# A change to a kernel

A Trainium2 kernel in Tile. Each change is traced through the code before it is run; then its result is given, and at the end why.

## The inputs

From the reference program:

~~~python
D_MODEL = 1024
BATCH = 1
SEQ = 256
DEPTH = 2
HEAD_DIM = 64
ROPE_DIM = HEAD_DIM // 4
ROPE_THETA = 500000.0
Q_BLOCK = 128
FOX_HEADS = D_MODEL // (2 * HEAD_DIM)
NSA_HEADS = D_MODEL // (2 * HEAD_DIM)
NSA_KV_GROUPS = 2
NSA_HPG = NSA_HEADS // NSA_KV_GROUPS
CMP_BLOCK = 32
CMP_STRIDE = 16
CMP_HIDDEN = 2 * HEAD_DIM
SLC_BLOCK = 64
SLC_TOPK = 16
WINDOW = 512
DIFF_HEADS = D_MODEL // (2 * HEAD_DIM)
MEM_TOKENS = 256
MEM_HEADS = 4
D_FF = 256 * math.ceil(8 * D_MODEL / 3 / 256)
N_EVEN = (DEPTH + 1) // 2
N_ODD = DEPTH // 2
RMS_EPS = 1e-6
FOX_W = FOX_HEADS * HEAD_DIM
NSA_W = NSA_HEADS * HEAD_DIM
NSA_KV_W = NSA_KV_GROUPS * HEAD_DIM
EVEN_SPLITS = (FOX_W, FOX_W, FOX_W, FOX_HEADS, NSA_W) + (NSA_KV_W,) * 6 + (3 * NSA_HEADS,)
EVEN_IN = sum(EVEN_SPLITS)
MIX_W = FOX_W + NSA_W
DIFF_QK_W = DIFF_HEADS * 2 * HEAD_DIM
DIFF_V_W = DIFF_HEADS * 2 * HEAD_DIM
ODD_IN = 2 * DIFF_QK_W + DIFF_V_W
MEM_W = MEM_HEADS * HEAD_DIM
GRID_W = 64
EPS = 1e-6
NA_HEADS = 8
def setup_inputs(seed=0):
    out = dict(first_inputs(seed))
    for name, value in second_inputs(seed + 1).items():
        if name != "x":
            out[name + "_2"] = value
    return out
def setup_inputs(seed=0):
    import zlib
    import numpy as np
    out = dict(_drawn_inputs(seed))
    spreads = {}
    factors = {'ev_cmp_pos_k': 8.0,
     'ev_cmp_pos_v': 3.152,
     'od_subln_g': 4.622,
     'ffn1_norm_2': 4.678,
     'na_q_norm_2': 8.0,
     'na_k_norm_2': 8.0,
     'na_rpb_2': 26.411,
     'gla_gf_bias_2': 55.808,
     'gla_gb_bias_2': 57.512,
     'gla_out_norm_2': 7.679,
     'mla_cq_norm_2': 8.0,
     'mla_ckv_norm_2': 6.295,
     'mla_q_norm_2': 8.0,
     'mla_k_norm_2': 8.0,
     'ffn2_norm_2': 4.799,
     'gla_gf_up_2': 8.0,
     'gla_gb_up_2': 8.0}
    for name, (base, spread) in spreads.items():
        noise = np.random.default_rng([zlib.crc32(name.encode()), seed]).standard_normal(out[name].shape)
        drawn = base * np.exp(spread * noise) if base else spread * noise
        out[name] = __import__('jax').numpy.asarray(drawn.astype(out[name].dtype))
    for name, factor in factors.items():
        out[name] = (out[name] * factor).astype(out[name].dtype)
    return out
~~~

## The kernel

This version passes the check below. Parts that the changes do not touch are left out, as marked.

~~~python
import functools
import itertools
import math
from contextlib import ExitStack, contextmanager
import numpy as np
import concourse.bass as bass
import concourse.tile as tile
from concourse import bacc, mybir
from concourse.bass_utils import run_bass_kernel_spmd
from concourse.masks import make_identity
F32 = mybir.dt.float32
F32R = mybir.dt.float32r
# ... lines 13 to 27 left out
HEAD, TAIL = 4, 6
AHEAD = 8
POINTS = "0123456789abc"
HOLD = {
    "even": "0115556666669abb",
    "odd": "346888899999aabb",
    "mix": "----------------",
    "mem0": "---125667889abcc",
# ... lines 36 to 42 stand in the diff
    out = []
    for n0 in range(0, N, nn):
        for k0 in range(0, K // 128, kk):
            for k in range(k0, k0 + kk, PIECE // nn):
# ... lines 47 to 62 left out
def pack_even(w, wo):
    c = np.cumsum([0, 512, 512, 512, 8, 512, 128, 128, 128, 128, 128, 128, 24])
    fq, fk, fv, fl, nq, kc, vc, ks, vs, kw, vw, gl = [w[:, c[i]:c[i + 1]] for i in range(12)]
# ... lines 66 to 81 left out
def pack_mix(w):
    c = np.cumsum([0, 512, 512, 512, 256, 256, 512, 512, 16, 16, 256, 256, 64, 3072])
    nq, nk, nv, gq, gk, gv, gr, gf, gb, cq, ckv, kr, gt = [w[:, c[i]:c[i + 1]] for i in range(13)]
# ... lines 85 to 87 left out
    return np.concatenate(out), np.concatenate([b for i in (0, 1, 2) for b in blocks(gt[:, i * D:(i + 1) * D], 8, 512)])
# ... lines 89 to 99 left out
def pack_rpb(rpb):
    tok = np.arange(256)
    r, c = tok // 64, tok % 64
    c0 = np.clip(c - 8, 0, 48)
    ok = (c[None, :] >= c0[:, None]) & (c[None, :] < c0[:, None] + 16)
    dr = np.broadcast_to(r[None, :] - r[:, None] + 7, (256, 256))
# ... lines 106 to 112 stand in the diff
    g["mem"] = a["mem"][0]
    g["pos"] = np.ascontiguousarray(a["positions"][0].reshape(2, 128).T)
    inv = (500000.0 ** (-np.arange(8) / 8.0)).astype(np.float32)
    g["inv"] = np.ascontiguousarray(np.broadcast_to(np.concatenate([inv, inv]), (128, 16)))
# ... lines 117 to 133 left out
    half = 32
# ... lines 135 to 138 left out
    for l in range(2):
# ... lines 140 to 145 left out
        cols = [np.concatenate([naq, naq]), np.concatenate([nak, nak]), a["gla_out_norm_2"][l]]
# ... lines 147 to 154 left out
        br = []
# ... lines 156 to 160 left out
class Net:
    def __init__(self, ctx, tc, ins, out):
        self.tc, self.nc, self.ins, self.out = tc, tc.nc, ins, out
        p = lambda name, bufs, **kw: ctx.enter_context(tc.tile_pool(name=name, bufs=bufs, **kw))
        self.const = p("const", 1)
        self.wraw = p("wraw", 4)
        self.slots = p("slots", 5)
        self.act = p("act", 2)
        self.small = p("small", 20)
        self.ps = p("ps", 4, space=PSUM)
# ... lines 171 to 190 left out
    def point(self, act, dve):
        self.points.append((act, dve))
    def hold_next(self, name, points):
        self.hold = [points[POINTS.index(c)] if c != "-" else () for c in HOLD[name]]
    def tile(self, shape, dt, tag, bufs=None):
        if tag == "half-":
            tag, bufs = "half", BUFS["half"][0]
        elif tag in BUFS:
            n = BUFS[tag]
            bufs = n[bool(self.side)]
            tag += self.side if tag not in ("P", "PT") else ""
        return self.act.tile(shape, dt, name=self.name(tag), tag=tag, bufs=bufs)
    def c(self, shape, name, dt=F32):
        n = math.prod(shape[1:]) * (2 if dt == BF else 4)
        self.const_bytes += -(-n // 32) * 32
        return self.const.tile(shape, dt, name=name)
    def sm(self, n=1):
        return self.small.tile([128, 16], F32, name=self.name("sm"), tag="sm" + self.side)[:, :n]
    def bank(self, tag):
# ... lines 210 to 227 stand in the diff
        n = k * 256
# ... lines 229 to 242 left out
        for _ in range(2):
# ... lines 244 to 258 left out
        self.identb = c([128, 128], "identb", BF)
# ... lines 260 to 265 left out
        cm = self.tile([128, 128], F32, "half")
        nc.gpsimd.memset(cm, 0.0)
        self.sel(cm, [[-1, 128]], 0, 1, NEG)
        self.causal = c([128, 128], "causal", BF)
        nc.vector.tensor_copy(self.causal, cm)
    def sel(self, dst, pat, base, mult, fill=0.0):
        self.nc.gpsimd.affine_select(dst, dst, pattern=pat, compare_op=ALU.is_ge, fill=fill, base=base,
                                     channel_multiplier=mult)
    def rows(self, dst, src, off=0, queue=None):
        n = dst.shape[-1]
        (queue or self.nc.gpsimd).dma_start(dst, bass.AP(tensor=src.tensor, offset=src.offset + off, ap=[[0, 128], [1, n]]))
    def gain(self, name, i, queue=None):
        g = self.u(i)
        self.rows(g, self.ins[name], queue=queue)
# ... lines 280 to 287 left out
        raw = self.wraw.tile([128, PIECE], F32, name=self.name("raw"), tag="raw")
        self.nc.sync.dma_start(raw[:, :n], bass.AP(tensor=src.tensor, offset=src.offset + off, ap=[[n, 128], [1, n]]))
        st[1] = off + 128 * n
# ... lines 291 to 294 left out
        for k0 in range(0, kk, per):
# ... lines 296 to 307 left out
    def split(self, hi, lo, src, scale=1.0):
# ... lines 309 to 316 left out
        mm = self.nc.tensor.matmul
        mm(out, a[0], b[0], start=first, stop=False)
        mm(out, a[0], b[1], start=False, stop=False)
        mm(out, a[1], b[0], start=False, stop=last)
    def mmx(self, out, w, k, first, last):
        mm = self.nc.tensor.matmul
# ... lines 323 to 327 left out
    def evac(self, dst, src, scale=1.0):
        self.flip ^= 1
        if self.flip or not isinstance(scale, float):
            a = self.nc.scalar.activation(dst, src, AF.Copy, scale=scale)
        elif scale == 1.0:
            a = self.nc.vector.tensor_copy(dst, src)
        else:
            a = self.nc.vector.tensor_scalar(dst, src, scale, None, op0=ALU.mult)
        self.last_evac = a.ins
    def rsq(self, parts, n=1):
# ... lines 338 to 347 left out
        junk = self.tile([128, 512], F32, "xn")
# ... lines 349 to 353 left out
        junk = self.tile([128, 512], F32, "xn")
# ... lines 355 to 357 left out
    def transposes(self, src, m):
        v = self.bank("t" if self.side else "u").rearrange("p (k n) -> p k n", k=4)
        for j in range(m):
            self.nc.tensor.transpose(v[:, j], src[:, j * 128:(j + 1) * 128], self.identf)
        return v[:, :m]
    def transpose_split(self, xT, src, t, k0, scale=1.0):
# ... lines 364 to 367 left out
    def prenorm(self, xT, t, g, src=None, later=False):
# ... lines 369 to 374 left out
            xn = self.tile([128, 512], F32, "xn")
# ... lines 376 to 388 left out
            yn = self.tile([128, 512], F32, "xn")
# ... lines 390 to 408 left out
    def projT(self, st, xT, evac):
        w = self.chunk(st, KT, 256)
        for c in range(2):
            ps = self.bank("a")[:, :256]
            for i in range(KT):
                self.mm3(ps, self.cut(w[i], c * 128, 128), (xT[0][:, i], xT[1][:, i]), i == 0, i == KT - 1)
            evac(c, ps)
# ... lines 416 to 431 left out
    def ffn(self, st, xT, finish):
# ... lines 433 to 437 left out
        tq = lambda t: slice(t * 128, (t + 1) * 128)
        hpair = lambda: [self.tile([128, 2, 256], F32R, n) for n in ("P", "PT")]
        def swiglu(g, u):
            sg, hh = (self.tile([128, 256], F32, "half") for _ in range(2))
# ... lines 442 to 445 left out
        def down(t, f, w, hT, hs=range(2)):
# ... lines 447 to 457 left out
                v = self.tile([128, 256], F32, "half")
# ... lines 459 to 466 left out
        hs = [hpair() for _ in range(HEAD // 2)]
# ... lines 468 to 489 left out
        hs = [hpair() for _ in range(TAIL // 2)]
# ... lines 491 to 498 left out
    def softmax(self, S, bias=None):
        nc = self.nc
        n, w = S.shape[1], S.shape[2]
        P = self.tile([128, 512], F32, "P")
        P = P[:, :n * w].rearrange("p (n w) -> p n w", n=n)
        if bias is not None:
            nc.sync.dma_start(P, bias)
        nm, su, r = self.sm(n), self.sm(n), self.sm(n)
        if bias is None:
            nc.vector.reduce_max(nm, S, axis=AX.X, negate=True)
            src = S
        else:
            m = self.sm(n)
            for i in range(n):
                nc.vector.tensor_tensor_reduce(P[:, i], S[:, i], P[:, i], 1.0, -3e38, ALU.add, ALU.max,
                                               m[:, i:i + 1])
            nc.vector.tensor_scalar(nm, m, -1.0, None, op0=ALU.mult)
            src = P
        for i in range(n):
            a = nc.scalar.activation(P[:, i], src[:, i], AF.Exp, bias=nm[:, i:i + 1], accum_out=su[:, i:i + 1])
        self.exp = a.ins
        nc.vector.reciprocal(r, su)
        return P, r
    def scaled(self, P, r):
        for i in range(P.shape[1]):
            d = self.nc.vector.tensor_scalar(P[:, i], P[:, i], r[:, i:i + 1], None, op0=ALU.mult)
        self.point(self.exp, d.ins)
    def probsT(self, P):
        m = P.shape[-1] // 128
        ps = self.transposes(P, m)
        PT = self.tile([128, 4, 128], F32, "PT")
        self.evac(PT[:, :m], ps)
        if self.points:
# ... lines 532 to 565 stand in the diff
        nc.sync.dma_start(pi, self.ins["pos"])
        nc.vector.tensor_copy(pf, pi)
        inv = c([128, 16], "inv")
        nc.sync.dma_start(inv, self.ins["inv"])
# ... lines 570 to 572 left out
        r1 = two - h1
# ... lines 574 to 576 left out
        for dst, shift in ((self.ss, 0.0), (self.cc, 0.25)):
# ... lines 578 to 593 left out
        a, b = (self.tile([128, 8, 16], F32, "half")[:, :nh] for _ in range(2))
# ... lines 595 to 600 left out
    def even_consts(self):
        nc, c = self.nc, self.c
        ps = self.tile([128, 4, 128], F32, "tok")
# ... lines 604 to 623 left out
        z = self.tile([128, 512], F32, "xn")
# ... lines 625 to 629 left out
        self.lfm = c([128, 2, 2, 8], "lfm")
# ... lines 631 to 633 left out
        for s in "kv":
            self.c2[s], self.cp[s] = c([128, 64], "c2" + s), c([128, 16], "cp" + s)
            nc.sync.dma_start(self.c2[s], self.ins["c2" + s])
            nc.sync.dma_start(self.cp[s], self.ins["cp" + s])
    def even(self, xT, finish, filler):
        nc = self.nc
        mm = nc.tensor.matmul
# ... lines 641 to 653 stand in the diff
            tk = self.tile([128, 512], F32, "tok")
            self.rope(hd(tk), hd(ps), t, 8)
            self.evac(qT2[:, :, t * 128:(t + 1) * 128], self.transposes(tk, 4), 0.125)
        self.proj(st, xT, KT, (512, evq))
        with self.chain():
            self.compress(kk, v5)
            fl, fa = (self.tile([128, 2, 8], F32, n, 1) for n in ("fl", "fa"))
            gt = self.tile([128, 2, 32], F32, "gt", 1)[:, :, :24]
            for t in range(2):
                nc.vector.tensor_add(fl[:, t], kk[t][:, 384:392], self.fb)
                nc.scalar.activation(gt[:, t], kk[t][:, 392:416], AF.Tanh, scale=0.5)
            nc.vector.tensor_scalar(gt, gt, 1.0, 0.5, op0=ALU.add, op1=ALU.mult)
            nc.scalar.activation(fa, fl, AF.Abs)
# ... lines 667 to 674 stand in the diff
                mm(cps[0:8, i, 128:256], self.lfm[:, 0, i], self.ones, start=True, stop=False)
                mm(cps[0:8, i, 128:256], self.lfm[:, 1, i], self.triu, start=False, stop=True)
            self.split(self.cE[0][0:8], self.cE[1][0:8], cps[0:8], -1.0)
            oT = self.pair(0, KT)
            for t in range(2):
                S = self.bank("s")[:, :128].rearrange("p (n w) -> p n w", w=16)
# ... lines 681 to 686 left out
                P = self.tile([128, 8, 16], F32, "half")
# ... lines 688 to 694 left out
                PcT = self.probsT(self.flat(P))
                O = self.bank("o").rearrange("p (k n) -> p k n", k=4)
                for u in self.causal_units():
# ... lines 698 to 711 stand in the diff
                            mm(o, self.vcbd[:, 2 * p + h], PcT[:, 0], start=True, stop=False)
# ... lines 713 to 725 stand in the diff
        def bias(o, p, w):
            for e in self.cE:
                mm(o, self.pairsel[:, p], e[:, :, :w], start=False, stop=False)
        with self.chain():
# ... lines 730 to 746 stand in the diff
        filler()
        self.projy(self.stream("ev_out"), oT, KT, finish)
    def compress(self, kk, v5):
        nc = self.nc
        mm = nc.tensor.matmul
        kd = self.q4(3)
        for t in range(2):
            dup = self.tile([128, 512], F32, "tok")
# ... lines 755 to 774 left out
        x, u = (self.tile([128, 256], F32, "half")[0:64] for _ in range(2))
# ... lines 776 to 779 left out
        nc.scalar.activation(u, u, AF.Tanh, scale=math.sqrt(2.0 / math.pi))
# ... lines 781 to 785 left out
        gv = self.tile([128, 4, 32], F32, "half")
# ... lines 787 to 800 left out
        lp = self.tile([128, 256], F32, "half")
        self.rows(lp, self.ins["lam"], queue=nc.sync)
        pr = self.tile([128, 2, 64], F32, "half")
# ... lines 804 to 810 left out
        self.lamc = c([128, 1], "lamc")
# ... lines 812 to 816 left out
    def odd(self, xT, finish, filler):
        nc = self.nc
        mm = nc.tensor.matmul
        self.mode("ring")
        st = self.stream("od_in")
# ... lines 822 to 824 left out
        def norm(O, t, half):
            of = O.rearrange("p k n -> p (k n)")
            r = self.rsq([self.ssqh(of, 4, 128)], 4)
            on = self.tile([128, 512], F32, "tok")
            nc.vector.tensor_mul(on.rearrange("p (k n) -> p k n", k=4), O,
# ... lines 830 to 841 stand in the diff
                self.evac(qT[:, :, t * 128:(t + 1) * 128], self.transposes(tk, 4), 0.125)
            V = self.v2(2 * half + 1)
# ... lines 844 to 864 stand in the diff
                        f()
# ... lines 866 to 872 stand in the diff
                        late.append(functools.partial(norm, O, t, half))
                        if half == 1 and i == 2:
                            late.pop()()
        filler()
        self.projy(self.stream("od_out"), oT, KT, finish)
# ... lines 878 to 887 stand in the diff
        ms = self.ins["mem"].rearrange("(t p) d -> t p d", t=2)
# ... lines 889 to 892 left out
        for t in range(2):
            self.prenorm(mT, 0, g, self.u(u[t]))
            ps = self.bank("a")
            for i in range(KT):
                self.mm3(ps, (mT[0][:, i], mT[1][:, i]), w[i], i == 0, i == KT - 1)
# ... lines 898 to 906 stand in the diff
        wq = self.chunk(self.stream(f"memq{l}"), KT, 256)
        self.gains()
        wo = self.chunk(self.stream(f"memo{l}"), 2, 1024)
# ... lines 910 to 916 stand in the diff
                self.evac(tk, ps, self.factor[t])
# ... lines 918 to 933 stand in the diff
                    for i in range(2):
                        self.mm3(y[n], (oT[0][:, i, tq(t)], oT[1][:, i, tq(t)]), self.cut(wo[i], n * 512, 512), i == 0,
                                 i == 1)
            self.point(*finish(t, y))
# ... lines 938 to 942 left out
        self.tri = c([128, 4, 128], "tri")
        nc.gpsimd.memset(self.tri, 1.0)
        for i, (step, base) in enumerate(((1, 0), (-1, -1), (-1, 0), (1, -1))):
# ... lines 946 to 956 left out
    def mix_loads(self, l):
        nc = self.nc
        self.cols = self.tile([128, 9], F32, "cols", 2)
# ... lines 960 to 963 left out
        rg = self.tile([128, 2, 64], F32, "rg", 1)
# ... lines 965 to 976 left out
    def na_qk(self, ps):
        nc = self.nc
        r = self.rsq([self.ssqh(ps, 8, 64)], 8)
        tk = self.tile([128, 512], F32, "tok")
        nc.vector.tensor_mul(tk.rearrange("p (h d) -> p h d", h=8), ps.rearrange("p (h d) -> p h d", h=8),
                             r[:, :, None].to_broadcast([128, 8, 64]))
        return self.transposes(tk, 4)
    def mix(self, l, xT, finish):
        nc = self.nc
        mm = nc.tensor.matmul
        self.mode("ring")
# ... lines 988 to 1006 stand in the diff
        def latent(t, ps, k0, c0):
            r = self.rsq([self.ssq(ps[:, :256], 256)])
            tk = self.tile([128, 256], F32, "half")
# ... lines 1010 to 1013 left out
        def ev1(t, ps):
            self.evac(kr[:, t], ps[:, 256:320])
            self.evac(gl[:, t], ps[:, 320:352])
            latent(t, ps, 0, 3)
# ... lines 1018 to 1024 stand in the diff
            def ev(n):
                def f(t, ps):
                    G[n, t] = self.tile([128, 512], F32, "tok")
# ... lines 1028 to 1043 left out
        steps, gla = self.gla_proj(st, xT, gl)
        y = [yna, None, None]
        todo = list(range(4))
        for c in MIX:
            if c == "M":
                with self.chain():
                    mla = self.mla_proj(l, cT, kr)
# ... lines 1051 to 1059 left out
            elif c == "b":
                self.proj(br, y[n // 2], 4, (512, branch(n // 2, G, n % 2, False)))
            else:
                steps[c]()
# ... lines 1064 to 1084 stand in the diff
    def rot(self, dst, x, i, t, n):
        nc = self.nc
        a = self.tile([128, 4, 64], F32, "half-")[:, :n]
# ... lines 1088 to 1094 left out
    def mla_proj(self, l, cT, kr):
        nc = self.nc
        mm = nc.tensor.matmul
        tq = lambda t: slice(t * 128, (t + 1) * 128)
        cols = self.cols
        cq = (cT[0][:, 0:2], cT[1][:, 0:2])
# ... lines 1101 to 1107 stand in the diff
        bc = lambda r, d: r[:, :, None].to_broadcast([128, 4, d])
        def nope(dst, t, ps, r, gcol):
            tk = self.tile([128, 512], F32, "tok")
# ... lines 1111 to 1116 left out
        for t in range(2):
            ps = self.bank("s")
            mul(ps, t, ckv, w, 0, 512)
            kk = self.sm(4)
            nc.vector.tensor_scalar(kk, self.ssqh(ps, 4, 192), self.ssq(kr[:, t], 192), None, op0=ALU.add)
            r = self.rsq([kk], 4)
            nope(knT, t, ps, r, cols[:, 8:9])
            kro = self.tile([128, 1, 64], F32, "kro", 2)
# ... lines 1125 to 1131 stand in the diff
        w = self.chunk(st, 2, 768)
        for t in range(2):
            ps, pr = self.bank("s"), self.bank("s")[:, :256]
# ... lines 1135 to 1137 left out
            nope(qnT, t, ps, r, cols[:, 7:8])
            qx = self.tile([128, 4, 64], F32, "half-")
            nc.vector.tensor_mul(qx, h4(pr), bc(r, 64))
# ... lines 1141 to 1166 stand in the diff
        nc = self.nc
# ... lines 1168 to 1174 stand in the diff
                nc.tensor.transpose(ps[0:32, 0:128], gl[:, t], self.identf)
                self.evac(self.gT[0:32, tq(t)], ps[0:32, 0:128])
            la = self.v2(4)
# ... lines 1178 to 1183 left out
            nc.scalar.activation(la, la, AF.Ln, bias=1.0)
            nc.vector.tensor_sub(ls, ls, la)
        def evqk(t, ps):
# ... lines 1187 to 1204 stand in the diff
        h42 = lambda a: a.rearrange("p (h e d) -> p h e d", h=4, e=2)
        dps = self.bank("u")[:, :16].rearrange("p (h c) -> p h c", h=4)
# ... lines 1207 to 1210 left out
        nc.scalar.activation(dec, dps, AF.Exp, scale=1.0 / 16.0)
        qeT = self.q4(4)
        S = self.u(0, 2).rearrange("p (h c v) -> p h c v", h=4, c=4)
# ... lines 1214 to 1216 left out
        def step(r, h, c, prev, u):
            nc.vector.scalar_tensor_tensor(S[r, h, c], S[r, h, prev], dec[r, h, prev:prev + 1], u, op0=ALU.mult,
                                           op1=ALU.add)
        for t in range(2):
# ... lines 1221 to 1225 left out
            for i in range(3):
                E = self.tile([128, 512], F32, "tok")
                nc.scalar.activation(E, eb if i == 2 else cb, AF.Exp, scale=-1.0 / 16.0 if i == 1 else 1.0 / 16.0)
                c = 0 if i == 0 else 256
                v = qk[:, t, c:c + 256].rearrange("p (h d) -> p h d", h=4)[:, :, None, :].to_broadcast([128, 4, 2, 64])
                nc.vector.tensor_mul(h42(E), h42(E), v)
# ... lines 1232 to 1271 stand in the diff
                for i in range(2):
                    o = O[i * 64:i * 64 + 64, h]
# ... lines 1274 to 1277 left out
            tk = self.tile([128, 512], F32, "tok")
# ... lines 1279 to 1283 left out
    def run(self, stages):
        nc = self.nc
# ... lines 1286 to 1293 stand in the diff
            nxt = {}
            def gains():
                v = {"even": 6, "odd": 6, "mem": 2}.get(kind, 0)
# ... lines 1297 to 1349 left out
for _l in range(2):
    STAGES += [("ffn", f"f1{_l}", f"f1n{_l}", 0.5), ("mix", _l, f"mn{_l}", 1.0), ("ffn", f"f2{_l}", f"f2n{_l}", 0.5)]
def build(tc, ins, out, stages=None):
# ... lines 1353 to 1359 stand in the diff
    with tile.TileContext(nc, schedule_with_timeline_sim=True) as tc:
        build(tc, ins, out)
    r = run_bass_kernel_spmd(nc, [arrays], core_ids=[0])
    return r.results[0]["out_0_dram"].reshape(1, 256, D)
~~~

## The check

Each version is built for the chip and then run in the instruction-level simulator with its race detector on. The run must end, and the outputs must be finite and agree with the reference within bounds. A version can fail by a data race, a semaphore race, a deadlock, NaN or inf, wrong values, a read of memory that it has not written, or a refusal by the build. The simulator fills memory that was never written with NaN and refuses most reads of bytes that still belong to an earlier tile. Tile gives a tile its slot at its first write; tiles of one tag take their slots in the order in which the code first writes them, while other ready work may be reordered; a deadlock over slots is found when the kernel is built. The race detector takes semaphore waits and drains, with what follows from them, as order. Queue order serves between TensorE's matmuls and transposes, except in the row-tile case below; on another engine it does not order a compute instruction's write after an earlier compute instruction's read, whatever the distance. It also counts as data races, when nothing orders them, two engines on one PSUM bank and 32-partition quadrant, reads included; two matmuls from different row tiles of one tiling mode into one bank and quadrant; and two Pool instructions in which different Q7 cores both read or both write the same 16 partitions, the cores being counted from each operand's start partition. A wait on an engine's compute instruction covers its earlier compute instructions. Most reads of SBUF or PSUM bytes last written under another tensor's name are refused, padding included.

## Change 1, to the kernel above

~~~diff
--- before.py
+++ after.py
@@ -36,7 +36,7 @@
     "mem1": "1235566779abbbcc",
 }
 MIX = "lqvrgBbgbMAgbgb"
-BUFS = {"tok": (3, 2), "half": (3, 2), "xn": (2, 1), "P": (3, 3), "PT": (3, 3)}
+BUFS = {"tok": (3, 2), "half": (3, 2), "xn": (2, 1), "P": (4, 4), "PT": (5, 5)}
 H8 = (0, 4, 1, 5, 2, 6, 3, 7)
 def blocks(w, kk, nn):
     K, N = w.shape
@@ -106,7 +106,7 @@
     dc = np.where(ok, c[None, :] - c[:, None] + 15, 31)
     padded = np.full((8, 15, 32), NEG, np.float32)
     padded[:, :, :31] = rpb
-    return np.ascontiguousarray(padded[:, dr, dc].reshape(4, 2, 2, 128, 256).transpose(0, 2, 3, 1, 4))
+    return np.ascontiguousarray(padded[:, dr, dc].reshape(2, 2, 2, 2, 128, 256).transpose(0, 3, 2, 4, 1, 5))
 def lay_out(a):
     g = {}
     g["x"] = a["x"][0]
@@ -210,18 +210,14 @@
         return self.ps.tile([128, 512], F32, name=self.name("ps_" + tag), tag=tag, bufs=1 if tag in "tu" else 2)
     def slot(self, tag, dt):
         return self.slots.tile([128, 2048], dt, name=self.name(tag), tag=tag, bufs=RING if tag == "ring" else SLOTS)
-    def begin(self, na, nr, nk=()):
+    def begin(self, na, nr):
         nc = self.nc
         self.A = [self.slot("slot", F32) for _ in range(na)]
         self.R = [self.slot("slot", F32R) for _ in range(nr)]
-        self.K = [self.slot("slot", F32).rearrange("p (a b n) -> p a b n", a=4, b=2) for _ in nk]
         for a in self.A:
             nc.gpsimd.memset(a[:, 0:1], 0.0)
         for r in self.R:
             nc.vector.tensor_copy(r[:, 0:1], self.zero)
-        for k, n in zip(self.K, nk):
-            nc.gpsimd.memset(k[0:64, :n, 1], 0.0)
-            nc.gpsimd.memset(k[64:128, :n, 0], 0.0)
     def u(self, i, n=1):
         return self.A[i // 2][:, i % 2 * 1024:(i % 2 + n) * 1024]
     def pair(self, i, k):
@@ -532,34 +528,46 @@
             act, dve = self.points[-1]
             self.point(*((self.last_evac, dve) if self.flip else (act, self.last_evac)))
         return PT
+    def probs(self, Ss, biases=(None, None)):
+        PTs = []
+        for S, bias in zip(Ss, biases):
+            P, r = self.softmax(S, bias)
+            self.scaled(P, r)
+            PTs.append(self.probsT(self.flat(P)))
+        return PTs
     def flat(self, P):
         return P.rearrange("p n w -> p (n w)")
     def q4(self, i):
         return self.u(i).rearrange("p (k n) -> p k n", k=4)
     def v2(self, i):
         return self.u(i).rearrange("p (t n) -> p t n", t=2)
-    def kpair(self, kb, k0, v, t):
-        m = v.shape[1]
-        s = slice(t * 128, t * 128 + v.shape[2])
-        for i in range(2):
-            h = slice(i * 64, (i + 1) * 64)
-            self.evac(kb[h, k0:k0 + m, i, s], v[h])
     def causal_units(self):
-        return [(0, 128, (0, 1)), (0, 128, (2, 3))] + [(1, 256, (p,)) for p in range(4)]
-    def score_unit(self, unit, qT, kb, extra=None, mask=True):
+        return [(0, 128, (0, 1, 2, 3)), (1, 256, (0, 1)), (1, 256, (2, 3))]
+    def score_unit(self, unit, qT, kT, extra=None, mask=True):
         mm = self.nc.tensor.matmul
         t, w, prs = unit
-        S = self.bank("s").rearrange("p (n w) -> p n w", w=w)
+        n = len(prs)
+        S = [self.bank("s")[:, :n * w].rearrange("p (n w) -> p n w", w=w) for _ in range(2)]
         q = slice(t * 128, (t + 1) * 128)
         for i, p in enumerate(prs):
-            o = S[:, 2 * i:2 * i + 2]
-            mm(o, qT[:, p, q], kb(p)[:, :, :w], start=True, stop=not mask)
+            for h in range(2):
+                r = slice(h * 64, h * 64 + 64)
+                mm(S[h][:, i], qT[r, p, q], kT(p)[r, :w], start=i == 0 or not mask, stop=not mask)
+        for h in range(2):
             if extra:
-                extra(o, p, w)
+                for i in range(0, n, 2):
+                    extra(S[h][:, i:i + 2], prs[i] + h, w)
             if mask:
-                mm(o[:, :, w - 128:], self.identb, self.causal[:, None, :].to_broadcast([128, 2, 128]), start=False,
+                mm(S[h][:, :, w - 128:], self.identb, self.causal[:, None, :].to_broadcast([128, n, 128]), start=False,
                    stop=True)
-        return S[:, :2 * len(prs)]
+        return S
+    def weigh(self, O, V, PTs, prs, nb, c0=0):
+        for i, p in enumerate(prs):
+            for h in range(2):
+                for b in range(nb):
+                    c = c0 + p * 128 + h * 64
+                    self.nc.tensor.matmul(O[h * 64:h * 64 + 64, p], V[:, b, c:c + 64], PTs[h][:, i * nb + b], start=b == 0,
+                                          stop=b == nb - 1)
     def rope_consts(self):
         nc, c = self.nc, self.c
         pi, pf = c([128, 2], "pos_i", I32), c([128, 2], "pos_f")
@@ -641,13 +649,13 @@
         self.mode("ring")
         st = self.stream("ev_in")
         hd = lambda a: a.rearrange("p (h d) -> p h d", d=64)
-        kb2, kb = self.K
+        kT, kT2 = self.q4(8), self.u(9)[:, :512].rearrange("p (b n) -> p b n", b=2)
         kk = [self.u(2)[:, t * 416:(t + 1) * 416] for t in range(2)]
         v5 = self.u(1)[:, :768].rearrange("p (t n) -> p t n", t=2)
         def evk(t, ps):
             self.rope(hd(kk[t][:, 0:384]), hd(ps[:, 0:384]), t, 6)
             self.evac(kk[t][:, 384:416], ps[:, 384:416])
-            self.kpair(kb2, 0, self.transposes(kk[t][:, 128:384], 2), t)
+            self.evac(kT2[:, :, t * 128:(t + 1) * 128], self.transposes(kk[t][:, 128:384], 2))
         self.proj(st, xT, KT, (416, evk), (384, lambda t, ps: self.evac(v5[:, t], ps)), tags="ao")
         qT2 = self.q4(0)
         def evq(t, ps):
@@ -667,8 +675,9 @@
             nc.scalar.activation(fa, fa, AF.Exp, scale=-1.0)
             nc.scalar.activation(fa, fa, AF.Ln, bias=1.0)
             nc.vector.tensor_scalar(fl, fl, 0.0, None, op0=ALU.min)
+            by = lambda a: a.rearrange("p t (a b c) -> p t a b c", a=2, b=2)
             for i in range(2):
-                nc.vector.tensor_sub(self.lfm[:, :, i, i::2], fl[:, :, i::2], fa[:, :, i::2])
+                nc.vector.tensor_sub(by(self.lfm[:, :, i])[:, :, :, :, i], by(fl)[:, :, :, i], by(fa)[:, :, :, i])
             cps = self.bank("t").rearrange("p (a b) -> p a b", a=2)
             for i in range(2):
                 mm(cps[0:8, i, 0:128], self.lfm[:, 0, i], self.triu, start=True, stop=True)
@@ -698,14 +707,15 @@
                     if u[0] != t:
                         continue
                     w, prs = u[1:]
-                    PTs = []
+                    PTs = [[], []]
                     for br in range(2):
-                        S = self.score_unit(u, qT2, lambda p: kb2[:, br])
-                        P, r = self.softmax(S)
-                        r2 = self.sm(r.shape[-1])
-                        nc.vector.tensor_mul(r2, r, gt[:, t, 8 + 8 * br + 2 * prs[0]:8 + 8 * br + 2 * prs[-1] + 2])
-                        self.scaled(P, r2)
-                        PTs.append(self.probsT(self.flat(P)))
+                        for h, S in enumerate(self.score_unit(u, qT2, lambda p: kT2[:, br])):
+                            P, r = self.softmax(S)
+                            r2 = self.sm(r.shape[-1])
+                            c = 8 + 8 * br + 2 * prs[0] + h
+                            nc.vector.tensor_mul(r2, r, gt[:, t, c:c + 2 * len(prs) - 1:2])
+                            self.scaled(P, r2)
+                            PTs[br].append(self.probsT(self.flat(P)))
                     for i, p in enumerate(prs):
                         for h in range(2):
                             o = O[h * 64:h * 64 + 64, p]
@@ -713,13 +723,13 @@
                             for br in range(2):
                                 for b in range(t + 1):
                                     c = 128 + br * 128 + h * 64
-                                    mm(o, v5[:, b, c:c + 64], PTs[br][:, (2 * i + h) * (t + 1) + b], start=False,
+                                    mm(o, v5[:, b, c:c + 64], PTs[br][h][:, i * (t + 1) + b], start=False,
                                        stop=br == 1 and b == t)
                 s = slice(t * 128, (t + 1) * 128)
                 self.split(oT[0][:, 4:8, s], oT[1][:, 4:8, s], O)
         qT, V = self.q4(2), self.v2(5)
         for j in range(2):
-            self.projT(st, xT, lambda c, ps: self.kpair(kb, 2 * j + c, ps[:, None, :], 0))
+            self.projT(st, xT, lambda c, ps: self.evac(kT[:, 2 * j + c], ps))
         for j in range(2):
             self.projT(st, xT, lambda c, ps: self.evac(qT[:, 2 * j + c], ps, 0.125))
         self.proj(st, xT, KT, (512, lambda t, ps: self.evac(V[:, t], ps)))
@@ -730,17 +740,10 @@
             O = None
             for u in self.causal_units():
                 t, w, prs = u
-                S = self.score_unit(u, qT, lambda p: kb[:, p], bias)
-                P, r = self.softmax(S)
-                self.scaled(P, r)
-                PT = self.probsT(self.flat(P))
+                PTs = self.probs(self.score_unit(u, qT, lambda p: kT[:, p], bias))
                 if prs[0] == 0:
                     O = self.bank("o").rearrange("p (k n) -> p k n", k=4)
-                for i, p in enumerate(prs):
-                    for h in range(2):
-                        for b in range(t + 1):
-                            mm(O[h * 64:h * 64 + 64, p], V[:, b, p * 128 + h * 64:p * 128 + h * 64 + 64],
-                               PT[:, (2 * i + h) * (t + 1) + b], start=b == 0, stop=b == t)
+                self.weigh(O, V, PTs, prs, t + 1)
                 if prs[-1] == 3:
                     s = slice(t * 128, (t + 1) * 128)
                     self.split(oT[0][:, 0:4, s], oT[1][:, 0:4, s], O)
@@ -830,12 +833,11 @@
                                  r[:, :, None].to_broadcast([128, 4, 128]))
             self.transpose_split(oT, on, t, 4 * half, self.subg)
         for half in range(2):
-            kb = self.K[half]
-            qT = self.q4(2 * half)
+            kT, qT = self.q4(8 + half), self.q4(2 * half)
             def evk(t, ps):
                 tk = self.tile([128, 512], F32, "tok")
                 self.rope(hd(tk), hd(ps), t, 8)
-                self.kpair(kb, 0, self.transposes(tk, 4), t)
+                self.evac(kT[:, :, t * 128:(t + 1) * 128], self.transposes(tk, 4))
             def evq(t, ps):
                 tk = self.tile([128, 512], F32, "tok")
                 self.rope(hd(tk), hd(ps), t, 8)
@@ -844,21 +846,21 @@
             self.proj(st, xT, KT, (512, evk), (512, evq), tags=("ao", "a")[half])
             self.proj(st, xT, KT, (512, lambda t, ps: self.evac(V[:, t], ps)))
             with self.chain():
-                units = self.causal_units()
-                for i, (ua, ub) in enumerate(zip(units[::2], units[1::2])):
-                    t = ua[0]
+                for i, u in enumerate(self.causal_units()):
+                    t, w, prs = u
+                    n = len(prs)
+                    S1, S2 = self.score_unit(u, qT, lambda p: kT[:, p])
+                    (P1, r1), (P2, r) = self.softmax(S1), self.softmax(S2)
+                    r2 = self.sm(n)
+                    nc.vector.tensor_scalar(r2, r, self.lamc, None, op0=ALU.mult)
                     Pd = self.tile([128, 4, 128], F32, "tok").rearrange("p a b -> p (a b)")
-                    for j, u in enumerate((ua, ub)):
-                        w, prs = u[1:]
-                        P, r = self.softmax(self.score_unit(u, qT, lambda p: kb[:, p]))
-                        r2 = self.sm(r.shape[-1])
-                        nc.vector.tensor_scalar(r2, r, self.lamc, None, op0=ALU.mult)
-                        for p in range(len(prs)):
-                            a, b = P[:, 2 * p], P[:, 2 * p + 1]
-                            d = Pd[:, j * 256 + p * w:j * 256 + (p + 1) * w]
-                            nc.vector.tensor_scalar(b, b, r2[:, 2 * p + 1:2 * p + 2], None, op0=ALU.mult)
-                            d = nc.vector.scalar_tensor_tensor(d, a, r[:, 2 * p:2 * p + 1], b, op0=ALU.mult,
-                                                               op1=ALU.subtract)
+                    for j in range(n):
+                        nc.vector.tensor_scalar(P2[:, j], P2[:, j], r2[:, j:j + 1], None, op0=ALU.mult)
+                        d = nc.vector.scalar_tensor_tensor(Pd[:, j * w:(j + 1) * w], P1[:, j], r1[:, j:j + 1], P2[:, j],
+                                                           op0=ALU.mult, op1=ALU.subtract)
+                        if j % 2:
+                            self.point(self.exp, d.ins)
+                    if n == 2:
                         self.point(self.exp, d.ins)
                     PT = self.probsT(Pd)
                     for f in late:
@@ -866,7 +868,7 @@
                     late = []
                     if i < 2:
                         O = self.bank("o").rearrange("p (k n) -> p k n", k=4)
-                    for j, p in enumerate(ua[2] + ub[2]):
+                    for j, p in enumerate(prs):
                         for b in range(t + 1):
                             mm(O[:, p], PT[:, j * (t + 1) + b], V[:, b, p * 128:(p + 1) * 128], start=b == 0, stop=b == t)
                     if i != 1:
@@ -878,10 +880,9 @@
     def mem_slots(self, l):
         nc = self.nc
         m = self.slot("slot", F32)
-        self.mkb[l] = m[:, :1024].rearrange("p (a b n) -> p a b n", a=2, b=2)
-        self.mV[l] = m[:, 1024:1536].rearrange("p (t n) -> p t n", t=2)
-        nc.gpsimd.memset(self.mkb[l][0:64, :, 1], 0.0)
-        nc.gpsimd.memset(self.mkb[l][64:128, :, 0], 0.0)
+        self.mkT[l] = m[:, :512].rearrange("p (a n) -> p a n", a=2)
+        self.mV[l] = m[:, 512:1024].rearrange("p (t n) -> p t n", t=2)
+        nc.gpsimd.memset(m[:, 0:1], 0.0)
     def mem_kv(self, l, u, r):
         nc = self.nc
         g = self.gain(f"mg{l}", u[2])
@@ -898,9 +899,8 @@
             tk = self.tile([128, 256], F32, "half")
             self.evac(tk, ps[:, :256])
             self.evac(self.mV[l][:, t], ps[:, 256:])
-            self.kpair(self.mkb[l], 0, self.transposes(tk, 2), t)
+            self.evac(self.mkT[l][:, :, t * 128:(t + 1) * 128], self.transposes(tk, 2))
     def mem(self, l, xT, finish):
-        mm = self.nc.tensor.matmul
         self.mode("ring")
         qT = self.u(0)[:, :512].rearrange("p (k n) -> p k n", k=2)
         oT = self.pair(0, 2)
@@ -910,7 +910,7 @@
         tq = lambda t: slice(t * 128, (t + 1) * 128)
         for t in range(2):
             with self.chain():
-                ps = self.bank("s")[:, :256]
+                ps = self.bank("ao"[t])[:, :256]
                 for i in range(KT):
                     self.mm3(ps, (xT[0][:, i, tq(t)], xT[1][:, i, tq(t)]), wq[i], i == 0, i == KT - 1)
                 tk = self.tile([128, 256], F32, "half")
@@ -918,16 +918,8 @@
                 q = self.nc.vector.tensor_scalar(qT[:, :, tq(t)], self.transposes(tk, 2), 0.125, None, op0=ALU.mult)
                 self.point(self.last_evac, q.ins)
                 O = self.bank("ao"[t])[:, :256].rearrange("p (k n) -> p k n", k=2)
-                for p in range(2):
-                    S = self.score_unit((t, 256, (p,)), qT, lambda p: self.mkb[l][:, p], mask=False)
-                    P, r = self.softmax(S)
-                    self.scaled(P, r)
-                    PT = self.probsT(self.flat(P))
-                    for h in range(2):
-                        for b in range(2):
-                            c = p * 128 + h * 64
-                            mm(O[h * 64:h * 64 + 64, p], self.mV[l][:, b, c:c + 64], PT[:, 2 * h + b], start=b == 0,
-                               stop=b == 1)
+                S = self.score_unit((t, 256, (0, 1)), qT, lambda p: self.mkT[l][:, p], mask=False)
+                self.weigh(O, self.mV[l], self.probs(S), (0, 1), 2)
                 self.point(*self.split(oT[0][:, 0:2, tq(t)], oT[1][:, 0:2, tq(t)], O))
                 y = [self.bank("ao"[t]) for _ in range(2)]
                 for n in range(2):
@@ -988,19 +980,16 @@
         st = self.stream(f"win{l}")
         tq = lambda t: slice(t * 128, (t + 1) * 128)
         cols = self.cols
-        kb = self.K[0]
+        kT = self.q4(8)
         qT, V = self.q4(0), self.v2(1)
         def evk(t, ps):
-            v = self.na_qk(ps)
-            for i in range(2):
-                h = slice(i * 64, (i + 1) * 64)
-                nc.scalar.activation(kb[h, :, i, tq(t)], v[h], AF.Copy, scale=cols[h, 1:2])
+            nc.scalar.activation(kT[:, :, tq(t)], self.na_qk(ps), AF.Copy, scale=cols[:, 1:2])
         def evq(t, ps):
             nc.scalar.activation(qT[:, :, tq(t)], self.na_qk(ps), AF.Copy, scale=cols[:, 0:1])
         self.proj(st, xT, KT, (512, evk), (512, evq), tags="ao")
         self.proj(st, xT, KT, (512, lambda t, ps: self.evac(V[:, t], ps)))
         with self.chain():
-            yna = self.na(l, qT, kb, V)
+            yna = self.na(l, qT, kT, V)
         cT = self.pair(2, 4)
         kr = self.u(5)[:, 512:640].rearrange("p (t n) -> p t n", t=2)
         gl = self.u(5)[:, 640:704].rearrange("p (t n) -> p t n", t=2)
@@ -1018,7 +1007,7 @@
         self.proj(st, xT, KT, (352, ev1))
         self.proj(st, xT, KT, (256, lambda t, ps: latent(t, ps, 2, 5)))
         gt, br = self.stream(f"wgt{l}"), self.stream(f"wbr{l}")
-        M = [self.v2(2), self.K[0][:, 2:4].rearrange("p a b n -> p (a b n)").rearrange("p (t n) -> p t n", t=2)]
+        M = [self.v2(2), self.v2(9)]
         mT = self.pair(0, KT)
         def gate(ns):
             G = {}
@@ -1064,21 +1053,14 @@
         G = gate((0, 1))
         self.proj(br, y[2], 4, *[(512, branch(2, G, n, True)) for n in range(2)], tags="as")
         self.projy(self.stream(f"wout{l}"), mT, KT, finish)
-    def na(self, l, qT, kb, V):
-        nc = self.nc
-        mm = nc.tensor.matmul
+    def na(self, l, qT, kT, V):
         yT = self.pair(0, 4)
         for t in range(2):
             O = self.bank("o").rearrange("p (k n) -> p k n", k=4)
-            for p in range(4):
-                S = self.score_unit((t, 256, (p,)), qT, lambda p: kb[:, p], mask=False)
-                P, r = self.softmax(S, self.ins[f"rpb{l}"][p, t])
-                self.scaled(P, r)
-                PT = self.probsT(self.flat(P))
-                for h in range(2):
-                    for b in range(2):
-                        c = p * 128 + h * 64
-                        mm(O[h * 64:h * 64 + 64, p], V[:, b, c:c + 64], PT[:, 2 * h + b], start=b == 0, stop=b == 1)
+            for i in range(2):
+                prs = (2 * i, 2 * i + 1)
+                S = self.score_unit((t, 256, prs), qT, lambda p: kT[:, p], mask=False)
+                self.weigh(O, V, self.probs(S, self.ins[f"rpb{l}"][i, t]), prs, 2)
             s = slice(t * 128, (t + 1) * 128)
             self.split(yT[0][:, :, s], yT[1][:, :, s], O)
         return yT
@@ -1101,7 +1083,7 @@
         ckv = (cT[0][:, 2:4], cT[1][:, 2:4])
         st = self.stream(f"mla{l}")
         knT, qnT = self.q4(1), self.q4(0)
-        kb = self.K[0]
+        krT = self.u(8)[:, :512].rearrange("p (k n) -> p k n", k=2)
         qrT = self.u(5)[:, :512].rearrange("p (k n) -> p k n", k=2)
         V = self.v2(6)
         h4 = lambda a: a.rearrange("p (h d) -> p h d", h=4)
@@ -1125,7 +1107,7 @@
             self.rot(kro, kr[:, t, None, :], 1, t, 1)
             krh = self.tile([128, 4, 64], F32, "half-")
             nc.vector.tensor_mul(krh, kro.to_broadcast([128, 4, 64]), bc(r, 64))
-            self.kpair(kb, 0, self.transposes(krh.rearrange("p h d -> p (h d)"), 2), t)
+            self.evac(krT[:, :, tq(t)], self.transposes(krh.rearrange("p h d -> p (h d)"), 2))
             pv = self.bank("s")
             mul(pv, t, ckv, w, 512, 512)
             self.evac(V[:, t], pv)
@@ -1141,26 +1123,25 @@
             qr = self.tile([128, 4, 64], F32, "half-")
             self.rot(qr, qx, 0, t, 4)
             self.evac(qrT[:, :, tq(t)], self.transposes(qr.rearrange("p h d -> p (h d)"), 2))
-        return qnT, qrT, knT, kb, V
-    def mla(self, qnT, qrT, knT, kb, V):
-        nc = self.nc
-        mm = nc.tensor.matmul
+        return qnT, qrT, knT, krT, V
+    def mla(self, qnT, qrT, knT, krT, V):
+        mm = self.nc.tensor.matmul
         tq = lambda t: slice(t * 128, (t + 1) * 128)
         yT = self.pair(2, 4)
         for t in range(2):
             O = self.bank("o").rearrange("p (k n) -> p k n", k=4)
-            for p in range(2):
-                S = self.bank("s").rearrange("p (n w) -> p n w", w=256)
-                for h in range(2):
-                    mm(S[:, h], qnT[:, 2 * p + h, tq(t)], knT[:, 2 * p + h], start=True, stop=False)
-                    mm(S[:, h], qrT[:, p, tq(t)], kb[:, p, h], start=False, stop=True)
-                P, r = self.softmax(S)
-                self.scaled(P, r)
-                PT = self.probsT(self.flat(P))
-                for h in range(2):
-                    for b in range(2):
-                        c = (2 * p + h) * 128
-                        mm(O[:, 2 * p + h], V[:, b, c:c + 128], PT[:, 2 * h + b], start=b == 0, stop=b == 1)
+            S = [self.bank("s").rearrange("p (n w) -> p n w", w=256) for _ in range(2)]
+            heads = [(p, h) for p in range(2) for h in range(2)]
+            for p, h in heads:
+                mm(S[h][:, p], qnT[:, 2 * p + h, tq(t)], knT[:, 2 * p + h], start=p == 0, stop=False)
+            for p, h in heads:
+                r = slice(h * 64, h * 64 + 64)
+                mm(S[h][:, p], qrT[r, p, tq(t)], krT[r, p], start=False, stop=p == 1)
+            PTs = self.probs(S)
+            for p, h in heads:
+                for b in range(2):
+                    c = (2 * p + h) * 128
+                    mm(O[:, 2 * p + h], V[:, b, c:c + 128], PTs[h][:, 2 * p + b], start=b == 0, stop=b == 1)
             self.split(yT[0][:, :, tq(t)], yT[1][:, :, tq(t)], O)
         return yT
     def gla_proj(self, st, xT, gl):
@@ -1168,7 +1149,7 @@
         mm = nc.tensor.matmul
         tq = lambda t: slice(t * 128, (t + 1) * 128)
         ls, qk, V, sr = self.v2(6), self.v2(2), self.v2(3), self.v2(7)
-        kb, vb = self.K[2], self.K[1]
+        keT = self.q4(10)
         def decays():
             for t in range(2):
                 ps = self.bank("u")
@@ -1187,18 +1168,14 @@
             nc.scalar.activation(qk[:, t, 0:256], ps[:, 0:256], AF.Copy, scale=0.125)
             nc.vector.tensor_copy(qk[:, t, 256:512], ps[:, 256:512])
         def evv(t, ps):
-            v = ps.rearrange("p (h d) -> p h d", h=4)
-            nc.scalar.activation(V[:, t], ps, AF.Copy)
-            for c in range(2):
-                h = slice(c * 64, c * 64 + 64)
-                nc.vector.tensor_copy(vb[h, :, c, tq(t)], v[h])
+            self.evac(V[:, t], ps)
         def evr(t, ps):
             th = self.tile([128, 512], F32, "tok")
             nc.scalar.activation(th, ps, AF.Tanh, scale=0.5)
             nc.vector.scalar_tensor_tensor(sr[:, t], th, 1.0, ps, op0=ALU.add, op1=ALU.mult)
         p = lambda f: lambda: self.proj(st, xT, KT, (512, f))
-        return {"l": decays, "q": p(evqk), "v": p(evv), "r": p(evr)}, (ls, qk, V, sr, kb, vb)
-    def gla(self, ls, qk, V, sr, kb, vb):
+        return {"l": decays, "q": p(evqk), "v": p(evv), "r": p(evr)}, (ls, qk, V, sr, keT)
+    def gla(self, ls, qk, V, sr, keT):
         nc = self.nc
         mm = nc.tensor.matmul
         tq = lambda t: slice(t * 128, (t + 1) * 128)
@@ -1232,40 +1209,40 @@
                 if i == 0:
                     self.evac(qeT[:, :, tq(t)], self.transposes(E, 4))
                 elif i == 1:
-                    self.kpair(kb, 0, self.transposes(E, 4), t)
+                    self.evac(keT[:, :, tq(t)], self.transposes(E, 4))
                 else:
-                    for g in range(2):
-                        U = self.bank("o").rearrange("p (h c v) -> p h c v", h=2, c=2)
-                        for j in range(2):
-                            h = 2 * g + j
-                            mm(U[:, j], E[:, h * 128:h * 128 + 128], vb[:, h, :, tq(t)], start=True, stop=True)
-                        hs = slice(2 * g, 2 * g + 2)
+                    U = [self.bank("o").rearrange("p (h v) -> p h v", h=4) for _ in range(2)]
+                    for h in range(4):
+                        hs = slice(h * 128, h * 128 + 128)
+                        for c in range(2):
+                            r = slice(c * 64, c * 64 + 64)
+                            mm(U[c][:, h], E[r, hs], V[r, t, hs], start=True, stop=True)
+                    if t == 0:
+                        nc.scalar.activation(S[b, :, 0], U[1][b], AF.Copy)
+                        nc.vector.tensor_copy(S[f, :, 1], U[0][f])
+                    else:
+                        nc.vector.tensor_copy(S[b, :, 2], U[1][b])
+                    for h in range(4):
                         if t == 0:
-                            nc.scalar.activation(S[b, hs, 0], U[b, :, 1], AF.Copy)
-                            nc.vector.tensor_copy(S[f, hs, 1], U[f, :, 0])
+                            step(f, h, 2, 1, U[1][f, h])
                         else:
-                            nc.vector.tensor_copy(S[b, hs, 2], U[b, :, 1])
-                        for j in range(2):
-                            h = 2 * g + j
-                            if t == 0:
-                                step(f, h, 2, 1, U[f, j, 1])
-                            else:
-                                step(f, h, 3, 2, U[f, j, 0])
-                                step(b, h, 1, 2, U[b, j, 0])
-                                step(b, h, 0, 1, S[b, h, 0])
+                            step(f, h, 3, 2, U[0][f, h])
+                            step(b, h, 1, 2, U[0][b, h])
+                            step(b, h, 0, 1, S[b, h, 0])
         yT = self.pair(1, 4)
         As = []
         for t in range(2):
             A = self.tile([128, 4, 128], F32, "PT")
             As.append(A)
-            for g in range(2):
-                ps = self.bank("s").rearrange("p (h e i) -> p h e i", h=2, e=2)
-                for i in range(2):
-                    for e in range(2):
-                        mm(ps[:, i, e], kb[:, 2 * g + i, e, tq(t)], qeT[:, 2 * g + i, tq(t)], start=True, stop=True)
-                tmp = self.tile([128, 512], F32, "tok").rearrange("p (h e i) -> p h e i", h=2, e=2)
-                nc.vector.tensor_mul(tmp, ps, self.tri[:, None, 0:2].to_broadcast([128, 2, 2, 128]))
-                nc.vector.tensor_add(A[:, 2 * g:2 * g + 2], tmp[:, :, 0], tmp[:, :, 1])
+            parts = [self.bank("s").rearrange("p (h i) -> p h i", h=4) for _ in range(2)]
+            for h in range(4):
+                for e in range(2):
+                    r = slice(e * 64, e * 64 + 64)
+                    mm(parts[e][:, h], keT[r, h, tq(t)], qeT[r, h, tq(t)], start=True, stop=True)
+            tmp = self.tile([128, 4, 128], F32, "tok")
+            for e, dst in enumerate((tmp, A)):
+                nc.vector.tensor_mul(dst, parts[e], self.tri[:, None, e].to_broadcast([128, 4, 128]))
+            nc.vector.tensor_add(A, A, tmp)
         for t, A in enumerate(As):
             O = self.bank("o").rearrange("p (h v) -> p h v", h=4)
             for h in range(4):
@@ -1286,8 +1263,8 @@
         self.early, self.factor = {}, {}
         first = ("ev_in", 832) if stages[0][0] == "even" else ("ffn0", 1024)
         self.load(stages[0][2], self.stream(first[0]), first[1])
-        self.mkb, self.mV = {}, {}
-        kinds = {"even": (4, 4, (2, 4)), "odd": (4, 3, (4, 4)), "mem": (2, 1), "mix": (4, 3, (4, 4, 4))}
+        self.mkT, self.mV = {}, {}
+        kinds = {"even": (5, 4), "odd": (5, 3), "mem": (2, 1), "mix": (6, 3)}
         names = [s[0] for s in stages]
         outs = self.out.rearrange("(t p) d -> t p d", t=2)
         for i, (kind, l, pre, post) in enumerate(stages):
@@ -1353,7 +1330,7 @@
     with ExitStack() as ctx:
         Net(ctx, tc, ins, out).run(stages or STAGES)
 def kernel(**inputs):
-    nc = bacc.Bacc("TRN2", target_bir_lowering=False, num_devices=1)
+    nc = bacc.Bacc("TRN2", target_bir_lowering=False, num_devices=1, dynamic_dma_scratch_size=8192)
     arrays = lay_out({k: np.asarray(v) for k, v in inputs.items()})
     ins = {k: nc.dram_tensor(k, v.shape, mybir.dt.from_np(v.dtype), kind="ExternalInput").ap() for k, v in arrays.items()}
     out = nc.dram_tensor("out_0_dram", (256, D), F32, kind="ExternalOutput").ap()
~~~

### Trace

1. Hunks in order.
- BUFS: P 3→4, PT 3→5.
- `pack_rpb`: new layout of the bias array.
- `begin`: the zero-padded K slots go.
- Helpers: `probs`, `weigh`, new units; `score_unit` returns two "s" banks, with K=64 operands.
- `even`: kT/kT2 in u(8)/u(9), permuted `lfm`, four PTs per unit.
- `odd`: P1/P2 from two banks.
- `mem`: mkT, and `ps` moved to bank "a"/"o".
- `mix`/`na`/`mla`/`gla`: plain kT, krT, keT, M in u(9), U and parts as bank pairs.
- `kinds`: (5,4), (5,3), (6,3).
- `kernel`: scratch 8192.

2. Space. P adds one and PT two tiles of 512 fp32: 3 × 2048 = 6144 B per partition. Neither tag gets a side suffix, so each counts once. The Trainium skill's SBUF page gives the SWDGE scratch as 16 KiB; 8192 returns 8192 B, more than is added. Slots per stage: even 10→9, odd 9→8, mix 10→9. What gpsimd issues in the printed code is `rows`, 128 row reads per transfer; no printed line shows a small ring overflowing.

3. Do the indices into A fit? Even and odd have five slots, so u(0)..u(9); kT=q4(8), kT2=u(9)[:, :512], and odd takes q4(8+half). Mix has six, u(0)..u(11); it uses 8, 9 and 10. u(8) holds na's kT, then krT; `mla_proj` is called after `yna = self.na(...)`, and both are views of one tile, so Tile orders the overwrite. Each region read is written for t=0 and t=1, or as full 256 columns by `projT`; the old zero halves are no longer read.

4. Row tiles. `mm(S[h][:, i], qT[r, p, q], kT(p)[r, :w], ...)` has K=64 at partition 0 or 64. Could rows 0 and 64 meet in one bank? For h=0 every matmul goes to S[0], for h=1 to S[1], each a full bank: n·w = 4·128 or 2·256 = 512 columns. The mask is full-height K=128, another tiling mode, after the scores. When a bank is reused with the other row tile, the new first write waits for the softmax readers of the old tile, which waited for its matmuls.

5. Accumulation bits. With the mask, `start=i == 0 or not mask`: at unit (0,128,(0,1,2,3)), i=0 clears the bank's bits, i=1..3 find clear bits on their own columns and overwrite, then bias and mask add. At w=256 the mask touches only columns 128..255 of each head; the other columns never see a stop, but stop has no effect on the chip by the PSUM page. Without the mask each head is one start/stop matmul, so clearing bits later does no damage.

6. Forget bias. `lfm` position 4a+2b+i receives head 4a+2i+b, the same parity-i positions as before, so the zeros elsewhere still stand. `extra(S[h][:, i:i+2], prs[i] + h, w)` picks rows 2p, 2p+1 with p=2a+h: row 4a+2h+i holds head 4a+2i+h, which is head h of pair 2a+i, the one in S[h][:, i]. For n=4 the second call uses prs[2]+h. The operands have three free dims of 2, as many as `h42(E)` already uses in `tensor_mul`.

7. NSA gates: c = 8+8br+2·prs[0]+h, step 2. Last case br=1, prs=(2,3), h=1: 21:24:2 gives 21 and 23, inside 24. For n=4, h=1: 17,19,21,23. Shapes equal r's n. V indexing `PTs[br][h][:, i * (t + 1) + b]`: t=0 i=3 gives 3; t=1 i=1,b=1 gives 3. Both in range.

8. Slot deadlock. In NSA PcT stays live through the units of t, and a unit holds four PTs: five, equal to the bufs. The next unit's first PT reuses one freed by matmuls earlier in code. At t=1 PcT needs a slot freed by t=0's matmuls, which depend on nothing later. P: odd holds P1 and P2, two of four. "s": two live, two bufs; `ps` and `pv` in `mla_proj` die before `score` code. In `mem`, ps, O and then two y banks share a tag; ps ends at `self.evac(tk, ps, ...)` and O at `split`, before y's first write.

9. Points feed HOLD, which is not changed. FoX: 6 units × 2 before, 3 × 2 banks × 2 now, 12 both times. NSA: 25 both. Mem: two scaled plus two probsT per t, both times. Odd: two per i plus probsT; n=4 fires at j=1,3, n=2 at j=1 and the extra one. The indices still exist.

10. rpb. (8,256,256) becomes (i,pr,h,t,q,k) and is transposed to (i,t,h,q,pr,k); `[i, t]` gives [h,128,2,256]. `zip(Ss, biases)` iterates that access pattern. It exhausts Ss first, so only items 0 and 1 are needed, each [128,2,256], matching P. Whether the class iterates through its indexing is not shown; this is left as a residual doubt.

11. `mla`: qn matmuls start at p=0 on each bank; p=1 overwrites clear bits on its columns. Then the K=64 rope parts add, row tile h only into S[h]. PTs[h][:, 2p+b] matches P[:, p] with two blocks. V columns (2p+h)·128 agree.

12. `gla`. `mm(U[c][:, h], E[r, hs], V[r, t, hs])`: both operands start at c·64, bank U[c] takes only row tile c. Two "o" banks are live at once; the tag has two. eb, whatever its bank, was last read by E's activation, earlier in code. Mapping old U[..., c] to U[c]: t=0 S[b,0]=U1, S[f,1]=U0, step f 2 adds U1; t=1 S[b,2]=U1, f 3 adds U0, b 1 adds U0, b 0 adds S[b,0]. It agrees. U[0][b] at t=0 is unread, but the read of U[0][f] covers all four matmuls. ScalarE and VectorE on U[1] share a tensor, and Tile serializes same-bank pairs.

13. parts[e] similarly takes row tile e; `self.tri[:, None, e]` is [128,1,128] broadcast over four heads. Each `tensor_mul` has one PSUM input, and the add reads A and tmp from SBUF, both at partition 0.

14. `odd`: S1, S2 are the two components of each differential head; Pd = P1·r1 − P2·r·lam, as before. O allocation at i=0,1 and `late` keep three trips. `weigh` finishes each (p,h) group over b before the next start.

15. Weighing. No certain fault emerged. The riskiest new accesses are the K=64 matmuls; `S = [self.bank("s")... for _ in range(2)]` with S[h] per row tile closes them. Residual doubts are the iteration in step 10, the unseen scheduling holds and unprinted lines. A pass is forecast.

Verdict before the run: it passes the check (chance of passing: 77 in 100).

### Result

The version passed the check. It also gave the right result on a Trainium2 chip.

## Why change 1 passed

A near version deadlocked:

~~~text
DeadlockException: Deadlock detected!
Tile rg_2751_15904 (needed by I-15905, InstDMACopy from kernel.py::272) is waiting for a slot of tag 'rg' of pool 'act' (bufs=1); all of that tag's slots are held by rg_1714_9649.
Tile PT_149_833 (needed by I-834, InstActivation from kernel.py::327) is waiting for a slot of tag 'PT' of pool 'act' (bufs=4); all of that tag's slots are held by PT_116_716, PT_126_752, PT_133_775, PT_142_810.
Tile ps_t_155_881 (needed by I-882, InstMatmult from kernel.py::357) is waiting for a slot of tag 't' of pool 'ps' (bufs=1); all of that tag's slots are held by ps_t_148_828.
[cut]
~~~

From that version to this one:

~~~diff
--- before.py
+++ after.py
@@ -37,5 +37,5 @@
 }
 MIX = "lqvrgBbgbMAgbgb"
-BUFS = {"tok": (3, 2), "half": (3, 2), "xn": (2, 1), "P": (4, 4), "PT": (4, 4)}
+BUFS = {"tok": (3, 2), "half": (3, 2), "xn": (2, 1), "P": (4, 4), "PT": (5, 5)}
 H8 = (0, 4, 1, 5, 2, 6, 3, 7)
 def blocks(w, kk, nn):
@@ -553,5 +553,5 @@
             for h in range(2):
                 r = slice(h * 64, h * 64 + 64)
-                mm(S[h][:, i], qT[r, p, q], kT(p)[r, :w], start=True, stop=not mask)
+                mm(S[h][:, i], qT[r, p, q], kT(p)[r, :w], start=i == 0 or not mask, stop=not mask)
         for h in range(2):
             if extra:
@@ -1134,8 +1134,8 @@
             heads = [(p, h) for p in range(2) for h in range(2)]
             for p, h in heads:
-                mm(S[h][:, p], qnT[:, 2 * p + h, tq(t)], knT[:, 2 * p + h], start=True, stop=False)
+                mm(S[h][:, p], qnT[:, 2 * p + h, tq(t)], knT[:, 2 * p + h], start=p == 0, stop=False)
             for p, h in heads:
                 r = slice(h * 64, h * 64 + 64)
-                mm(S[h][:, p], qrT[r, p, tq(t)], krT[r, p], start=False, stop=True)
+                mm(S[h][:, p], qrT[r, p, tq(t)], krT[r, p], start=False, stop=p == 1)
             PTs = self.probs(S)
             for p, h in heads:
~~~

The easiest place to break is the NSA loop in `even`. `PcT` is made once per t, and each unit then fills `PTs[br]` with one PT per branch and score bank, 2 × 2 = 4. The output matmuls come after all four: they open with `PcT[:, 0]` and end on the second branch's PTs. Five PT tiles are therefore live together, and `"PT": (5, 5)` holds exactly that.

The near version had `"PT": (4, 4)`. In its message PT_149_833, written by an activation, waits while PT_116_716, PT_126_752, PT_133_775 and PT_142_810 hold all four slots. These are likely `PcT` and three of the unit's PTs; in code order the last read of each comes after a matmul that needs the unit's fourth PT. ps_t_155_881 waiting on ps_t_148_828 fits: that bank is likely the transpose which PT_149 was to evacuate. The rg wait is likely downstream. Slot rule: stated with the check; live set: code.

The same diff changes `start=True` to `start=i == 0 or not mask`, and in `mla` to `start=p == 0`. The Trainium skill's PSUM page says a starting matmul clears the written-bits of the whole bank in its quadrants. With the old flags a later head's start would clear an earlier head's bits, and on the chip the bias, mask or rope matmul would overwrite its scores: wrong values there, not run.

The trace in hindsight. Step 8 decided it: PcT plus four PTs make "five, equal to the bufs", which is the count the near version's message bears out. Step 5, with step 11 for `mla`, closed the other risk by following which start clears which bits. Step 2's small DMA ring, step 6's `pairsel` rows and step 12's `eb` and the f/b halves rested on left-out lines; step 10 left open whether the bias access pattern can be iterated. The passing run settles that iteration and the build's space. It shows no fault from the halved ring or the permuted `lfm` in this kernel.

To carry over. When a loop is changed to produce more transposed tiles before the matmuls that consume them, count every tile of that tag alive at once, including one made outside the loop, against its bufs. When several heads share a PSUM bank, check that no later start clears bits that a pending accumulation still needs.
